# A change to a kernel

A Trainium2 kernel in Tile. Each change is traced through the code before it is run; then its result is given, and at the end why.

## The inputs

From the reference program:

~~~python
D_MODEL = 2048
BATCH = 1
SEQ = 256
DEPTH = 1
GLA_HEADS = 4
GLA_KEY_DIM = D_MODEL // 2
GLA_VAL_DIM = D_MODEL
GLA_HEAD_K = GLA_KEY_DIM // GLA_HEADS
GLA_HEAD_V = GLA_VAL_DIM // GLA_HEADS
GK_RANK = 16
GATE_LOGIT_NORMALIZER = 16.0
GLA_CHUNK = 64
DIFF_HEAD_DIM = 64
DIFF_HEADS = D_MODEL // (2 * DIFF_HEAD_DIM)
DIFF_QK_DIM = DIFF_HEADS * 2 * DIFF_HEAD_DIM
DIFF_VAL_DIM = DIFF_HEADS * 2 * DIFF_HEAD_DIM
Q_BLOCK = 128
SPLIT_SIZES = (
    GLA_KEY_DIM,
    GLA_KEY_DIM,
    GLA_VAL_DIM,
    GLA_VAL_DIM,
    GK_RANK,
    DIFF_QK_DIM,
    DIFF_QK_DIM,
    DIFF_VAL_DIM,
    DIFF_VAL_DIM,
    D_MODEL,
    D_MODEL,
)
N_IN = 4 * GLA_KEY_DIM // 2 + 2 * GLA_VAL_DIM + GK_RANK + 2 * DIFF_QK_DIM + 2 * DIFF_VAL_DIM + 2 * D_MODEL
EPS = 1e-6
kernel_name = "gla_diffattn_gated_hybrid"
_drawn_inputs = setup_inputs
def setup_inputs(seed: int = 0) -> dict:
    key = jax.random.key(seed)
    ks = jax.random.split(key, 13)
    f32 = jnp.float32
    x = jax.random.normal(ks[0], (BATCH, SEQ, D_MODEL), f32)
    pre_norm_g = 1.0 + 0.02 * jax.random.normal(ks[1], (DEPTH, D_MODEL), f32)
    post_norm_g = 1.0 + 0.02 * jax.random.normal(ks[2], (DEPTH, D_MODEL), f32)
    w_in = jax.random.normal(ks[3], (DEPTH, D_MODEL, N_IN), f32) * D_MODEL ** -0.5
    gla_gk_w2 = jax.random.normal(ks[4], (DEPTH, GK_RANK, GLA_KEY_DIM), f32) * GK_RANK ** -0.5
    gla_gk_b = 0.1 * jax.random.normal(ks[5], (DEPTH, GLA_KEY_DIM), f32)
    gla_norm_g = 1.0 + 0.02 * jax.random.normal(ks[6], (DEPTH, GLA_HEAD_V), f32)
    diff_lambda = 0.1 * jax.random.normal(ks[7], (DEPTH, 4, DIFF_HEAD_DIM), f32)
    diff_norm_g = 1.0 + 0.02 * jax.random.normal(ks[8], (DEPTH, 2 * DIFF_HEAD_DIM), f32)
    w_branch_a = jax.random.normal(ks[9], (DEPTH, GLA_VAL_DIM, D_MODEL), f32) * GLA_VAL_DIM ** -0.5
    w_branch_b = jax.random.normal(ks[10], (DEPTH, DIFF_VAL_DIM, D_MODEL), f32) * DIFF_VAL_DIM ** -0.5
    w_out = jax.random.normal(ks[11], (DEPTH, D_MODEL, D_MODEL), f32) * D_MODEL ** -0.5
    return {"x": x, "pre_norm_g": pre_norm_g, "post_norm_g": post_norm_g, "w_in": w_in,
            "gla_gk_w2": gla_gk_w2, "gla_gk_b": gla_gk_b, "gla_norm_g": gla_norm_g,
            "diff_lambda": diff_lambda, "diff_norm_g": diff_norm_g,
            "w_branch_a": w_branch_a, "w_branch_b": w_branch_b, "w_out": w_out}
def setup_inputs(seed=0):
    import zlib
    import numpy as np
    out = dict(_drawn_inputs(seed))
    spreads = {}
    factors = {}
    for name, (base, spread) in spreads.items():
        noise = np.random.default_rng([zlib.crc32(name.encode()), seed]).standard_normal(out[name].shape)
        drawn = base * np.exp(spread * noise) if base else spread * noise
        out[name] = __import__('jax').numpy.asarray(drawn.astype(out[name].dtype))
    for name, factor in factors.items():
        out[name] = (out[name] * factor).astype(out[name].dtype)
    return out
~~~

## The kernel

This version passes the check below. Parts that the changes do not touch are left out, as marked.

~~~python
from contextlib import ExitStack
import concourse.bass as bass
from concourse import mybir
from concourse._compat import with_exitstack
F32 = mybir.dt.float32
F32R = mybir.dt.float32r
BF16 = mybir.dt.bfloat16
U8 = mybir.dt.uint8
AF = mybir.ActivationFunctionType
ALU = mybir.AluOpType
AX = mybir.AxisListType
P = 128
D = 2048
S = 256
KT = D // P
EPS = 1e-6
LAM_INIT = 0.2
LEVELS = (1, 2, 4, 8, 16, 32, 64)
VG = (416, 416, 416, 416, 400)
RANK = 16
AHEAD = 3
PHASE_AHEAD = 4
LANES = 3
X_LOADS = {0: (2, 2), 1: (4, 4), 2: (8, 4), 3: (12, 4)}
ROWS = {"two": 2, "tok": 4, "chan": KT}
WARM = 10
PRODUCTS = (1, 3, 2, 5, 6, 7, 4)
SETS = 10
MERGE = (0, 1, 6, 7)
GLA_GATES = (8, 9)
LEAD = 11
LINKS = {(3, 1): ("a", 0), (2, 0): ("a", 1), (7, 1): ("b", 0), (4, 0): ("b", 1)}
RAWS_AT = ((4, 1, 0), (2, 0, 1), (5, 1, 0))
PAIRS = [(g, pair) for g in range(4) for pair in range(2)]
EARLY = 3
PARTNERED = ((2, 1), (5, 1), (6, 0), (6, 1), (7, 0), (7, 1))
MORE_PARTNERS = ((0, 1, 0), (0, 1, 1), (0, 3, 1), (0, 5, 0))
SPILL_AT = (3, 0, 0)
PACE = {"linear": 1.5, "pairs": 1.75}
BIG = 18
MORE = 16
BRIDGE = 512
PUT_OFF = 6
LATE = (1, 5, 3, 6, 2, 7, 4)
LATE_COLS = ((0, 512), (1536, 1024))
LATE_ORDER = ".....p.p..pp.p.pp.p.p.pp.p.pp" ".pp.pp.p.pp.p.p.pp.p.pp"
BRANCH_COLS = (512, 0)
BRANCH_ORDER = ".p.p.p.p.pp.pp.pp.p.p.p..p"
HALF_SETS = ("ys0", "os0", "os1")
PARTS = ((0, 768, 0), (1024, 1664, 1), (1664, 2048, 0), (768, 1024, 1))
ENDS = ((0, 256, 0), (256, 768, 0), (1536, 2048, 0), (768, 1024, 0))
TURNED = (1024, 1536)
def chunk_plan():
    plan = [("v0", "two", "w_in", [(6144, RANK), (2048, 2 * VG[0] - RANK)])]
    at = 2 * VG[0] - RANK
    for g, n in enumerate(VG[2:]):
        plan.append((f"v{g + 2}", "tok", "w_in", [(2048 + at, n)]))
        at += n
    for hf in range(2):
        for name, base in (("k", 1024), ("q", 0)):
            for c in range(4):
                plan.append((f"{name}{hf}{c}", "chan", "w_in", [(base + 512 * hf + P * c, P)]))
    o = 6144 + RANK
    for s in range(2):
        plan.append((f"set{s}", "set", "w_in", [(o + 10240 + 1024 * s, 1024)]))
    for s in range(2, 6):
        plan.append((f"set{s}", "set", "w_in", [(o + base + 512 * (s - 2), 512) for base in (4096, 6144)]))
    for s in range(2):
        plan.append((f"set{s + 6}", "set", "w_in", [(o + 8192 + 1024 * s, 1024)]))
    for i, s in enumerate(GLA_GATES):
        plan.append((f"set{s}", "set", "w_in", [(4096 + 1024 * i, 1024)]))
    for g in range(4):
        for c in range(4):
            for n, name in enumerate(("dq", "dk")):
                plan.append((f"{name}{g}{c}", "chan", "w_in", [(o + 2048 * n + 512 * g + P * c, P)]))
        for br in range(2):
# ... lines 77 to 83 left out
def tiles_of(n, kind):
    if kind == "set":
        return [(8 * i + 4 * t, 4, 512 * j, 512) for i in range(2) for j in range(2) for t in range(2)]
    if kind == "half":
        return [(4 * i, 4, 512 * j, 512) for i in range(2) for j in range(2)]
    if kind == "late":
        return [(r, 4, 0, n) for r in (8, 12)]
    return [(r, ROWS[kind], 0, n) for r in range(0, KT, ROWS[kind])]
def phase_steps():
    keys = ["v4"] + [f"{name}{hf}{c}" for hf in range(2) for name in ("k", "q") for c in range(4)]
    keys += [f"{name}{g}{c}" for g, pair in PAIRS[:EARLY] for name in ("dq", "dk") for c in (2 * pair, 2 * pair + 1)]
    other = [(key, r, h) for key in keys for r in range(4 if key == "v4" else 1) for h in range(2)]
    slots = [(s, prod, t) for s in range(SETS) for prod in PRODUCTS for t in range(2)]
    mixed = []
    for slot in slots:
        mixed += [("set", *slot, h) for h in range(2)]
        s, prod, t = slot
        for _ in range(((prod, t) in PARTNERED) + (slot in MORE_PARTNERS)):
            mixed.append(other.pop(0))
    return mixed + other
def half_set_steps(name):
    steps = []
    for prod in LATE:
        r = {1: 0, 2: 2}.get(prod)
        steps += [("part", name, prod, h) if r is None else (name, r, h) for h in range(2)]
    return steps
def branch_steps():
    plain = [("y03", r, h) for r in (2, 3) for h in range(2)]
    plain += [(f"y1{g}", r, h) for g in range(2) for r in range(2) for h in range(2)]
    parts = half_set_steps("ys0")
    return [(plain, parts)[n == "p"].pop(0) for n in BRANCH_ORDER]
def late_steps():
    plain = [(f"y1{g}", r, h) for g in (2, 3) for r in range(4) for h in range(2)]
    plain += [(f"o{g}", r, h) for r in range(2) for g in range(2) for h in range(2)]
    parts = half_set_steps("os0") + half_set_steps("os1")
    return [(plain, parts)[n == "p"].pop(0) for n in LATE_ORDER]
@with_exitstack
def hybrid_kernel(ctx: ExitStack, tc, xt, xn, preg, postg, w, w2, gkb, glag, lamv, diffg, ident_d, causal_d, lmask_d, out):
    nc = tc.nc
    pe, act, dve, pool, sp = nc.tensor, nc.scalar, nc.vector, nc.gpsimd, nc.sync
    const = ctx.enter_context(tc.tile_pool(name="const", bufs=1))
    wpool = ctx.enter_context(tc.tile_pool(name="wpool", bufs=3))
    big = ctx.enter_context(tc.tile_pool(name="big", bufs=BIG))
    dram = ctx.enter_context(tc.tile_pool(name="dram", bufs=1, space=bass.MemoryType.DRAM))
    psum = ctx.enter_context(tc.tile_pool(name="psum", bufs=4, space=bass.MemoryType.PSUM))
    joint = ExitStack()
    blocks = joint.enter_context(tc.tile_pool(name="blocks", bufs=2))
    pools = [joint.enter_context(tc.tile_pool(name="first", bufs=2))]
    count = [0]
    def u(shape, name, dtype=F32):
        count[0] += 1
        return big.tile(shape, dtype, tag="u", name=f"{name}_{count[0]}")
    def u2(shape, name, dtype=F32):
        count[0] += 1
        return pools[1].tile(shape, dtype, tag="u2", name=f"{name}_{count[0]}")
    def sm(shape, name, dtype=F32, bufs=2):
        count[0] += 1
        return pools[0].tile(shape, dtype, tag=name, name=f"{name}_{count[0]}", bufs=bufs)
    def t2(shape, name):
        count[0] += 1
        return pools[0].tile(shape, F32, tag="t2", name=f"{name}_{count[0]}", bufs=4 if len(pools) == 1 else 12)
    def spill(t, name):
        count[0] += 1
        d = dram.tile(list(t.shape), t.dtype, name=f"{name}_{count[0]}")
        tc.keep_in_program_order(pool.dma_start(d, t))
        return d
    def fetch(d, name, make, queue=pool):
        t = make(list(d.shape), name, d.dtype)
        tc.keep_in_program_order(queue.dma_start(t, d))
        return t
    def ps(tag):
        count[0] += 1
        return psum.tile([P, 512], F32, tag=tag, name=f"{tag}_{count[0]}")
    def f32(ap):
        return ap.bitcast(F32)
    at = {}
    off = 0
    for key, kind, _, cols in chunk_plan():
        at[key] = []
        for _, rows, _, n in tiles_of(sum(c for _, c in cols), kind):
            at[key].append((off, rows * n))
            off += P * rows * n
    def halves_of(*keys):
        return [(key, r, h) for key in keys for r in range(len(at[key])) for h in range(2)]
    def heads_order(pairs):
        return halves_of(*(f"{name}{g}{c}" for g, pair in pairs for name in ("dq", "dk") for c in (2 * pair, 2 * pair + 1)))
    seq = halves_of("v0", "v2", "v3") + phase_steps()
    seq += heads_order(PAIRS[EARLY:]) + halves_of(*(f"y0{g}" for g in range(4)))[:-4]
    seq += branch_steps() + late_steps() + halves_of("o2", "o3")
# ... lines 173 to 176 left out
    def weights(key, r):
        a, size = at[key][r]
        return w[a : a + P * size].rearrange("(p n) -> p n", p=P), size
    def block(s, i, t):
        return weights(f"set{s}", 2 * i + t)[0]
    def link(s, name, t):
        count[0] += 1
        c = blocks.tile([P, 2048], F32, tag="chain", name=f"{name}_{count[0]}", bufs=6)
        i = (pool if s else sp).dma_start(c, block(s, {"a": 0, "b": 3}[name], t))
        if s:
            tc.keep_in_program_order(i)
        chain[s, name, t] = c
# ... lines 189 to 207 left out
        def accumulate(name, i):
            tc.keep_in_program_order(pool.dma_start(chain[s, name, i][:, c], block(s, 1, i)[:, c], accum_op=ALU.add))
# ... lines 210 to 220 left out
    def part_link(s, name, make=u2):
        first, second = {"b": (3, None), "f": (3, 1), "e": (1, 0)}[name]
        for h in range(2):
            c = slice(1024 * h, 1024 * h + 1024)
            t = chain[s, name, h] = make([P, 1024], f"part_{name}")
            tc.keep_in_program_order(sp.dma_start(t, weights(s, first)[0][:, c]))
            if second is not None:
                tc.keep_in_program_order(pool.dma_start(t, weights(s, second)[0][:, c], accum_op=ALU.add))
# ... lines 229 to 239 left out
    def part_follow(e):
        if e[0] == "part" and e[2] == 5:
            s, h, other = e[1], e[3], chain[e[1], "b", e[3]]
        elif e[0] in HALF_SETS and e[1] == 2:
            s, h = e[0], e[2]
            other = raws[e[0], 2][:, 1024 * h : 1024 * h + 1024]
        else:
            return
        t = chain[s, "e", h]
        dve.tensor_tensor(out=t, in0=t, in1=other, op=ALU.add)
    def load(j):
# ... lines 251 to 254 left out
        if key == "v3" and r == 0:
            for i in range(2):
                link(0, "a", i)
        count[0] += 1
        alive[0] += 1
        raw = raws[key, r] = wpool.tile([P, 2048], F32, tag="raw", name=f"raw_{count[0]}")
# ... lines 261 to 267 left out
    def emit_plain(j, key, r, h):
        n = at[key][r][1] // 2
        if key == "v0":
            if j:
                prep_x(j)
            if 6 <= j < 14:
                square_x(j - 6)
        alive[0] -= h
        return raws[key, r][:, n * h : n * h + n]
    loaded = [0]
    joint_loads = [False]
    joined_stage = [0]
    alive = [0]
    def load_next(done):
        j = max(loaded[0], done)
        while j < len(seq) and not (len(seq[j]) == 3 and seq[j][2] == 0):
            j += 1
        if j < len(seq) and alive[0] < 3:
            load(j)
            loaded[0] = j + 1
    def emit_half():
        j = emitted[0]
        emitted[0] += 1
        e = seq[j]
        while loaded[0] < min(j + 2, len(seq)):
            if len(seq[loaded[0]]) == 3 and seq[loaded[0]][2] == 0:
                load(loaded[0])
            loaded[0] += 1
        joined = e[0] == "set"
        for link_ in part_links.get(e, ()):
            part_link(*link_)
        if e[0] == "part":
            r = chain[e[1], {3: "b", 7: "f"}.get(e[2], "e"), e[3]]
        else:
            r = emit_set(*e[1:]) if joined else emit_plain(j, *e)
        n = r.shape[1]
        if e[0] in ("o2", "o3") and j + 1 < len(seq):
            make = u if e == ("o3", 1, 0) else u2
            hi_t, lo_t = make([P, 1024], "keep", F32R), make([P, 1024], "keep", F32R)
        elif joined_stage[0] and (j - joined_stage[0]) % 4 == 3:
            hi_t, lo_t = u([P, 1024], "hi", F32R), u([P, 1024], "lo", F32R)
        else:
            hi_t = wpool.tile([P, 1024], F32R, tag="hi", name=f"hi_{j}")
            lo_t = wpool.tile([P, 1024], F32R, tag="lo", name=f"lo_{j}")
        fine = 2 if j < 2 else 1
        cuts = [(n * i // fine, n * (i + 1) // fine) for i in range(fine)]
        if j == 0:
            prep_x(0)
            a, b = cuts[0]
            tc.keep_in_program_order(dve.tensor_copy(hi_t[:, a:b], r[:, a:b]))
            a, b = cuts[1]
            tc.keep_in_program_order(act.activation(hi_t[:, a:b], r[:, a:b], AF.Copy))
        for a, b in cuts:
            if j:
                act.activation(hi_t[:, a:b], r[:, a:b], AF.Copy)
            dve.tensor_tensor(out=lo_t[:, a:b], in0=r[:, a:b], in1=f32(hi_t[:, a:b]), op=ALU.subtract)
        if joined:
            follow_set(*e[1:])
        part_follow(e)
        ready[j] = (e, hi_t, lo_t)
    used = [0]
    def take(key):
        j = used[0]
        used[0] += 1
        while emitted[0] < min(j + 1 + (PHASE_AHEAD if joined_stage[0] else AHEAD), len(seq)):
            emit_half()
        e, hi, lo = ready.pop(j)
        assert key in (e, e[0]), (e, key)
        return hi, lo
    xs = [u([P, 2, 2, S], "xs", F32R) for _ in range(8)]
    preg_s = const.tile([P, KT], F32, name="preg_s")
    xraw = [u([P, 4, S], "xraw") for _ in range(4)]
    def load_x(kt, n, queue=sp):
        tc.keep_in_program_order(queue.dma_start(xraw[kt // 4][:, kt % 4 : kt % 4 + n, :], xt[:, kt : kt + n, :]))
    tc.keep_in_program_order(act.dma_start(preg_s, preg))
    load_x(0, 2)
    act.preload_act_table_set("natural_log_exp_and_others")
    def x_ops(kt):
        return xs[kt // 2][:, kt % 2, 0, :], xs[kt // 2][:, kt % 2, 1, :]
    def prep_x(kt):
        i, j = kt // 4, kt % 4
        src = xraw[i][:, j, :]
        g = preg_s[:, kt : kt + 1]
        hi, lo = x_ops(kt)
        for i in (
            act.activation(hi, src, AF.Copy, scale=g),
            dve.scalar_tensor_tensor(out=lo, in0=src, scalar=g, in1=f32(hi), op0=ALU.mult, op1=ALU.subtract),
        ):
            if kt < 2:
                tc.keep_in_program_order(i)
    ssum = t2([P, 512], "ssum")
    def square_x(i):
        src = xraw[i // 2][:, 2 * (i % 2) : 2 * (i % 2) + 2, :].rearrange("p a t -> p (a t)")
        t = t2([P, 512], "xsq") if i else ssum
        tc.keep_in_program_order(act.activation(t, src, AF.Square))
        if i:
            dve.tensor_tensor(out=ssum, in0=ssum, in1=t, op=ALU.add)
    ident = const.tile([P, P], F32, name="ident")
    causal = const.tile([P, 3, P], F32, name="causal")
    lmask = const.tile([P, len(LEVELS) + 2, S], U8, name="lmask")
    gkb_s = const.tile([P, 8], F32, name="gkb_s")
    glag_s = const.tile([P, 4], F32, name="glag_s")
    diffg_s = const.tile([P, 1], F32, name="diffg_s")
    lam_s = sm([P, 4, 64], "lam_s", bufs=1)
    w2_tile = [blocks.tile([P, 8, P], F32, tag="s2h", name="w2_raw", bufs=1).rearrange("p a t -> p (a t)")]
# ... lines 373 to 388 left out
    ones = const.tile([P, P], F32, name="ones")
# ... lines 390 to 393 left out
    for _ in range(WARM):
        pe.matmul(warm[:, :BRIDGE], ones_b[:, :P], ones_b, start=True, stop=True)
    rstd = const.tile([P, 2], F32, name="rstd")
    half_rstd = const.tile([P, 2], F32, name="half_rstd")
    minus_half = const.tile([P, 2], F32, name="minus_half")
    minus_rstd = const.tile([P, 2], F32, name="minus_rstd")
    const.tile([P, 22], F32, name="margin")
    rstd_bc = const.tile([P, S], F32, name="rstd_bc")
    neg_lam = const.tile([P, 1], F32, name="neg_lam")
    neg_scale = const.tile([P, 2, 2], F32, name="neg_scale")
    score_scale = const.tile([P, 2], F32, name="score_scale")
    gla_eps = const.tile([P, 2], F32, name="gla_eps")
    neg_diffg = const.tile([P, 1], F32, name="neg_diffg")
    neg_half = const.tile([P, 8], F32, name="neg_half")
    pool.memset(neg_half, -0.5)
    def rsqrt(dst, src):
        pool.tensor_tensor(out=dst, in0=src, in1=neg_half[:, : src.free_size()], op=ALU.pow)
# ... lines 411 to 426 left out
    def norm_row():
        bank = ps("bg")
        for b in range(2):
            diag = sm([P, P], "diag")
            dve.tensor_scalar(out=diag, in0=ident, scalar1=rstd[:, b : b + 1], scalar2=None, op0=ALU.mult)
            pe.matmul(bank[:, P * b : P * b + P], ones, diag, start=True, stop=True)
        dve.tensor_copy(rstd_bc, bank[:, :S])
    def lam():
        late = tc.keep_in_program_order
        prod = sm([P, 2, 64], "lamp", bufs=1)
        for i in range(2):
            late(dve.tensor_tensor(out=prod[:, i, :], in0=lam_s[:, 2 * i, :], in1=lam_s[:, 2 * i + 1, :], op=ALU.mult))
        dots = sm([P, 2], "lamd", bufs=1)
        dve.tensor_reduce(out=dots, in_=prod, op=ALU.add, axis=AX.X)
        late(act.activation(dots, dots, AF.Exp))
        dve.tensor_scalar(out=neg_lam, in0=dots[:, 1:2], scalar1=dots[:, 0:1], scalar2=-LAM_INIT, op0=ALU.subtract, op1=ALU.add)
        dve.tensor_scalar(out=diffg_s, in0=diffg_s, scalar1=1.0 - LAM_INIT, scalar2=None, op0=ALU.mult)
        dve.tensor_scalar(out=neg_diffg, in0=diffg_s, scalar1=-1.0, scalar2=None, op0=ALU.mult)
    def x_pair(kt):
        return xs[kt // 2][:, kt % 2].rearrange("p i t -> p (i t)")
    tasks = []
    ts, heads = {}, {}
    DONE = object()
    done = set()
    latest = [None]
    eager = set()
    def advance(some):
        with tc.issue_after(latest[0]):
            for task in some:
                r = next(task, DONE)
                (eager.add if r == "go" else eager.discard)(task)
                if r is DONE:
                    tasks.remove(task)
    def pump(n=1):
        advance(tasks[:n])
    def pump_eager():
        advance([task for task in tasks[:2] if task in eager])
    beat = [0.0]
    def tick(part):
        if pinned[0] or not ts:
            return
        beat[0] += part
        pace = PACE["pairs" if "out" in done else "linear"]
        if beat[0] > pace - 0.01:
            beat[0] -= pace
            pump(LANES)
    def product(out, pairs, first, last, **kw):
        for n, (lhs, rhs) in enumerate(pairs):
            i = pe.matmul(out, lhs, rhs, start=first and n == 0, stop=last and n == len(pairs) - 1, **kw)
        return i.ins
# ... lines 477 to 496 left out
    def mm(*args, **kw):
        i = pe.matmul(*args, **kw)
        return tc.keep_in_program_order(i) if pinned[0] else i
    def half_tile(banks, n, q, ops, hi, lo, begin=0):
        for w, parts in ((hi, (0, 1)), (lo, (0,))):
            for j in range(2):
                kt = 2 * q + j
                a = ops(kt)
                for b in range(2):
                    for part in parts:
                        first, last = kt == begin and w is hi and part == 0, kt == KT - 1 and w is lo
                        i = mm(banks[b][:, :n], a[part][:, P * b : P * b + P], w[:, n * j : n * j + n], start=first, stop=last)
            latest[0] = i.ins
            tick(2 / 3 if w is hi else 1 / 3)
    def token_major(key, n, ops, step=1, upto=KT // 2):
        banks = [ps("mm"), ps("mm")]
        for q in range(upto):
            half_tile(banks, n, q, ops, *take(key))
            if not ts:
                pump(step)
        return banks
# ... lines 518 to 532 left out
    def channel_major(key):
        o = ps("mm")
        for h in range(2):
            half_channel(o, h, *take(key))
        return o[:, :S], o[:, S:]
    def gate(bank, b, dst):
        act.activation(dst, bank, AF.Silu, scale=rstd[:, b : b + 1])
    def split_out(bank, hi, lo, gain):
        act.activation(hi, bank, AF.Copy, scale=gain)
        dve.scalar_tensor_tensor(out=lo, in0=bank, scalar=gain, in1=f32(hi), op0=ALU.mult, op1=ALU.subtract)
    vh, vl = [None] * 4, [None] * 4
    vspill = [None] * 4
    lr = const.tile([P, 2, P], F32, name="lr")
    pool.memset(lr, 0.0)
    ones_r = const.tile([P, P], F32R, name="ones_r")
    def lend(tag, name, dtype=F32):
        count[0] += 1
        return blocks.tile([P, 8, P], dtype, tag=tag, name=f"{name}_{count[0]}", bufs=1).rearrange("p a t -> p (a t)")
    def forget_gate():
        w2_raw = w2_tile[0]
        w2_s = lend("s2l", "w2_s", F32R)
        top = lend("r3h", "w2h", F32R)
        r = slice(64, P)
        late = tc.keep_in_program_order
        late(act.activation(w2_s[:64, :], w2_raw[:64, :], AF.Copy))
        late(act.activation(top[r, :], w2_raw[r, :], AF.Copy))
        late(dve.tensor_tensor(out=w2_s[r, :], in0=w2_raw[r, :], in1=f32(top[r, :]), op=ALU.subtract))
        yield
        bank = ps("bg")
        for b in range(2):
            pe.transpose(bank[:, P * b : P * b + P], lr[:, b, :], ident)
        top = t2([P, 512], "lrh").bitcast(F32R)
        lrt = sm([P, S], "lrt", F32R, bufs=1)
        act.activation(top[:, :S], bank[:, :S], AF.Copy)
        for i in (0, 64):
            act.activation(lrt[i : i + 32, :], bank[i : i + 32, :S], AF.Copy)
            r = slice(i + 32, i + 64)
            dve.tensor_tensor(out=lrt[r, :], in0=bank[r, :S], in1=f32(top[r, :S]), op=ALU.subtract)
        yield
        gp.extend(u([P, 2, 4, P], "gp") for _ in range(2))
        for hf in range(2):
            for c in range(2):
                bank = ps("bg")
                for i in range(2):
                    ct = 4 * hf + 2 * c + i
                    o = bank[:, S * i : S * i + S]
                    pe.matmul(o, w2_s[:, P * ct : P * ct + P], lrt, start=True, stop=True)
                for i in range(2):
                    ct = 4 * hf + 2 * c + i
                    act.activation(gp[hf][:, :, 2 * c + i, :], bank[:, S * i : S * i + S].rearrange("p (b t) -> p b t", b=2), AF.Identity, bias=gkb_s[:, ct : ct + 1])
            yield
        e = [lend(tag, "e") for tag in ("r3h", "r3l")]
        z = [t.rearrange("p b c t -> p (b c t)") for t in gp]
        for hf in range(2):
            act.activation(e[hf], z[hf], AF.Abs)
            yield
            act.activation(e[hf], e[hf], AF.Exp, scale=-1.0)
            yield
        for hf in range(2):
            act.activation(e[hf], e[hf], AF.Ln, bias=1.0)
            yield
            dve.scalar_tensor_tensor(out=z[hf], in0=z[hf], scalar=0.0, in1=e[hf], op0=ALU.min, op1=ALU.subtract)
        gp[:] = [spill(t, "gp") for t in gp]
        done.add("gate")
    gp = []
    def evacuate(start, banks, n, lo):
        c0 = start
        while lo < n:
            h, c = c0 // 512, c0 % 512
            m = min(n - lo, 512 - c)
            if c == 0:
                vh[h], vl[h] = u([P, 2, 512], "vh", F32R), u([P, 2, 512], "vl", F32R)
            for b in range(2):
                src, r = banks[b][:, lo : lo + m], rstd[:, b : b + 1]
                hi = vh[h][:, b, c : c + m]
                act.activation(hi, src, AF.Copy, scale=r)
# ... lines 609 to 613 left out
    def first_groups(banks):
        for g in range(2):
            evacuate(VG[0] * g - RANK * g, banks[g], VG[0], RANK * (1 - g))
            if g == 0:
                for b in range(2):
                    for i in range(4):
                        act.activation(lr[:, b, 32 * i : 32 * i + RANK], banks[0][b][:, :RANK], AF.Copy, scale=rstd[:, b : b + 1])
    sums = {}
    put_off = []
    def sum_operands():
# ... lines 624 to 629 left out
        for n in range(2):
            count[0] += 1
            temps.append(blocks.tile([P, 2, 8, P], F32, tag="chain", name=f"temp_{count[0]}", bufs=6))
        r1, s2, s4 = (temps[n // 2][:, n % 2] for n in range(3))
        def part(i, j, q):
            return xraw[2 * j + q][:, :, P * i : P * i + P]
        def rows(t, q):
            return t[:, 4 * q : 4 * q + 4]
        def split(name, t):
            hi, lo = (blocks.tile([P, 8, P], F32R, tag=f"{name}{e}", name=f"{name}{e}", bufs=1) for e in "hl")
            act.activation(hi, t, AF.Copy)
            dve.tensor_tensor(out=lo, in0=t, in1=f32(hi), op=ALU.subtract)
            sums[name] = hi, lo
# ... lines 643 to 653 left out
        def last_sum():
            r3 = temps[1][:, 1]
            for q in range(2):
                dve.tensor_tensor(out=rows(r3, q), in0=part(0, 0, q), in1=part(1, 0, q), op=ALU.subtract)
            split("r3", r3)
        put_off.append(last_sum)
    def late():
        norm_row()
        yield
        lam()
        yield
# ... lines 665 to 676 left out
    def head_part(t, o, o2, scaled):
        act.activation(t, o2, AF.Copy)
        dve.tensor_tensor(out=t, in0=o, in1=t, op=ALU.add)
        if scaled:
            dve.tensor_tensor(out=t, in0=t, in1=rstd_bc, op=ALU.mult)
    def split_spill(t):
        hi = t2([P, 2, S], "dh")
        act.activation(hi.bitcast(F32R), t, AF.Copy)
        dve.tensor_tensor(out=t, in0=t, in1=hi, op=ALU.subtract)
        return spill(hi, "dh"), spill(t, "dl")
    def others():
# ... lines 688 to 694 left out
        for hf in range(2):
            for name in ("k", "q"):
                part = u([P, 2, 4, P], name)
                for c in range(4):
                    o = ps("bg")
                    for h in range(2):
                        half_channel(o, h, *take(f"{name}{hf}{c}"))
                        if h:
# ... lines 703 to 708 left out
                            if c == 3:
                                ts[name, hf] = spill(part, name)
                        yield
        for g, pair in PAIRS[:EARLY]:
# ... lines 713 to 723 left out
    def operand(prod, kt):
        if prod in (1, 2, 4):
            i, j = {1: (0, 0), 2: (0, 1), 4: (1, 1)}[prod]
            return [t[:, P * i : P * i + P] for t in x_ops(8 * j + kt)]
        return [t[:, kt, :] for t in sums[{3: "s4", 5: "r1", 6: "s2", 7: "r3"}[prod]]]
    owed = []
    def settle_owed():
        while owed:
            n, t, name = owed.pop(0)
            gspill[n] = spill(t, name)
# ... lines 734 to 738 left out
        def right_done(b):
            dst = halves["r"][:, b, :]
            if s in MERGE:
                act.activation(dst, dst, AF.Tanh, scale=minus_half[:, b : b + 1])
            else:
                act.activation(dst, dst, AF.Silu, scale=minus_rstd[:, b : b + 1])
        def left_done(b, src):
            if s in MERGE:
                act.activation(halves["l"][:, b, :], src, AF.Tanh, scale=half_rstd[:, b : b + 1])
            elif s in GLA_GATES:
                gate(src, b, halves["l"][:, b, :])
            else:
                act.activation(halves["l"][:, b, :], src, AF.Copy, scale=rstd[:, b : b + 1])
# ... lines 752 to 773 left out
                        elif prod in (1, 5):
                            kept[prod] = t2([P, 512], f"p{prod}")
                            act.activation(kept[prod], out, AF.Copy)
                        if prod == 5:
                            kept[3] = t2([P, 512], "p35")
                            dve.tensor_tensor(out=kept[3], in0=bank[3], in1=kept[5], op=ALU.add)
                        if prod == 6:
                            halves["r"] = u([P, 2, 512], "gr")
                            with tc.high_priority(offset=100):
                                dve.tensor_tensor(out=halves["r"][:, 0, :], in0=x, in1=kept[3], op=ALU.add)
                            right_done(0)
                        if prod == 2:
                            halves["l"] = u([P, 2, 512], "gl")
                            if not seeded:
                                dve.tensor_tensor(out=halves["l"][:, 0, :], in0=out, in1=kept[1], op=ALU.add)
                            left_done(0, out if seeded else halves["l"][:, 0, :])
                        if prod == 7:
                            with tc.high_priority(offset=100):
                                dve.tensor_tensor(out=halves["r"][:, 1, :], in0=x, in1=kept[5], op=ALU.add)
                            right_done(1)
                            owed.append((2 * s + 1, halves["r"], "gr"))
                        if prod == 4:
                            left_done(1, x)
                            owed.append((2 * s, halves["l"], "gl"))
                            if s + 1 == SETS:
                                settle_owed()
                    yield
    sets = (step for s in range(SETS) for step in block_products(s))
    rest = others()
    pinned[0] = joint_loads[0] = True
    joined_stage[0] = emitted[0]
    fetched = []
    for n, step in enumerate(phase_steps()):
        if n == PUT_OFF:
            put_off.pop()()
        if step == ("set", SETS - 1, 7, 1, 0):
            for hf in range(2):
                fetched.append([fetch(ts[name, hf], name, u) for name in ("q", "k")])
                gp[hf] = fetch(gp[hf], "gp", u)
        next(sets if step[0] == "set" else rest)
    for gen in (sets, rest):
        assert next(gen, DONE) is DONE
    pinned[0] = joint_loads[0] = False
    joined_stage[0] = 0
    joint.close()
    more = ctx.enter_context(tc.tile_pool(name="more", bufs=MORE))
    pools[:] = ctx.enter_context(tc.tile_pool(name="small", bufs=2)), more
    att = [None, None]
    def view(t, off, *dims):
        base = t[:, 0:1] if len(t.shape) == 2 else t.rearrange("p a b c -> p (a b c)")[:, 0:1]
        return bass.AP(base.tensor, base.offset + off, [list(base.ap[0])] + [list(d) for d in dims])
    def gla_scores(hf):
        q, k = fetched[hf]
        if hf:
            yield
        pre = gp[hf]
        aall = u2([P, 3, 2, P], "att")
        a = aall[:, :2]
        ah, al = u2([P, 3, 2, P], "ath", F32R), u2([P, 3, 2, P], "atl", F32R)
        att[hf] = ah, al
        flat3 = "p a h t -> p (a h t)"
        es, eh, el = aall.rearrange(flat3), ah.rearrange(flat3), al.rearrange(flat3)
        pairs = "p (g i t) -> p g i t"
        def add_pairs(dst, src, n):
            dst = dst.rearrange("p (g t) -> p g t", t=n)
            src = src.rearrange(pairs, i=2, t=n)
            dve.tensor_tensor(out=dst, in0=src[:, :, 0, :], in1=src[:, :, 1, :], op=ALU.add)
        flat4 = "p b c t -> p (b c t)"
        own = u2([P, 2, 4, P], "own")
        dve.tensor_tensor(out=own, in0=q, in1=k, op=ALU.mult)
        add_pairs(es[:, :512], own.rearrange(flat4), P)
        decay = u2([P, 1024], "decay")
        act.activation(decay, pre.rearrange(flat4), AF.Exp, scale=1.0 / 16.0)
        yield
        dve.tensor_tensor(out=q, in0=q, in1=decay.rearrange("p (b c t) -> p b c t", b=2, c=4), op=ALU.mult)
        total = pre.rearrange(flat4)
        yield
        for n, m in enumerate(LEVELS):
            segs = 256 // m
# ... lines 853 to 904 left out
    for hf in range(2):
        tasks.append(gla_scores(hf))
    oah, oal = [None] * 4, [None] * 4
    def gla_out():
        back = {}
        def bring(n):
            back[n] = [fetch(d, "vback", u) for d in vspill[n]]
        def weigh(n):
            hf, h = n // 2, n % 2
# ... lines 914 to 931 left out
        def turn_heads(hf, j):
            bank = ps("bg")
            for h in range(2):
                for b in range(2):
                    pe.transpose(bank[:, P * (2 * h + b) : P * (2 * h + b) + P], gates[2 * hf + h][:, b, P * j : P * j + P], ident)
            i = 2 * hf + j // 2
            hi = oah[i][:, j % 2].rearrange("p h t -> p (h t)")
            lo = oal[i][:, j % 2].rearrange("p h t -> p (h t)")
            split_out(bank, hi, lo, glag_s[:, j : j + 1])
# ... lines 941 to 963 left out
    def place(t, d, m, h):
        tc.keep_in_program_order(sp.dma_start(f32(t[64 * h : 64 * h + 64, m]), d[64 * m : 64 * m + 64]))
    scoring = {}
    waiting = [(g, pair) for g in range(4) for pair in range(2)]
    def diff_lane(n):
# ... lines 969 to 979 left out
        def ask():
            if waiting:
                ahead.append(waiting.pop(0))
                missing.extend(("q", "kh", "kl"))
        def arrive():
            if not missing or (*ahead[0], "dk") not in heads:
# ... lines 986 to 1022 left out
        def combine(w):
            z, prob = w["z"], w["prob"]
            c = sm([P, 2], "c", bufs=2)
            dve.reciprocal(out=c, in_=z[:, 2:4])
            dve.scalar_tensor_tensor(out=c, in0=z[:, 0:2], scalar=neg_lam, in1=c, op0=ALU.mult, op1=ALU.mult)
            for b in range(2):
                lo, up = cuts[b]
                dve.scalar_tensor_tensor(out=prob[0][:, lo:up], in0=prob[1][:, lo:up], scalar=c[:, b : b + 1], in1=prob[0][:, lo:up], op0=ALU.mult, op1=ALU.add)
        def turned(w):
            bank = ps("bg")
            for i in range(3):
                pe.transpose(bank[:, P * i : P * i + P], w["prob"][0][:, P * i : P * i + P], ident)
            w["wt"] = w["prob"][1]
            act.activation(w["wt"], bank[:, :384], AF.Copy)
# ... lines 1037 to 1057 left out
        def scaled(w):
            for b in range(2):
                act.activation(w["out"][:, b, :], w["out"][:, b, :], AF.Copy, scale=w["scale"][:, b : b + 1])
# ... lines 1061 to 1099 left out
        while ahead:
# ... lines 1101 to 1114 left out
            if g not in values:
                values[g] = [fetch(gspill[2 * g + 4 + i], name, u, sp) for i, name in enumerate(("dv", "ub"))]
            yield
            scores(two)
# ... lines 1119 to 1135 left out
    tasks.append(gla_out())
    tasks.extend(diff_lane(n) for n in range(2))
    def half_sums(copies, to):
        one, two = copies
        a11, a21, a12, a22 = (t[:, :, P * i : P * i + P] for t in (one, two) for i in range(2))
        def split(name, t):
            hi, lo = (t2([P, 4, P], f"{name}{x}") for x in "hl")
            to[name] = hi.bitcast(F32R), lo.bitcast(F32R)
            act.activation(to[name][0], t, AF.Copy)
            dve.tensor_tensor(out=to[name][1], in0=t, in1=hi, op=ALU.subtract)
# ... lines 1146 to 1156 left out
    for n in range(4):
        gates.append(fetch(gspill[2 * GLA_GATES[0] + n], "ua", u2))
    def diff_heads(g, pair):
        for name in ("dq", "dk"):
            t = t2([P, 2, S], name)
            for c in range(2):
                head_part(t[:, c, :], *channel_major(f"{name}{g}{2 * pair + c}"), name == "dk")
            heads[g, pair, name] = split_spill(t)
    def a_ops(kt):
        h, j = kt // 4, kt % 4
        i = 2 * (h // 2) + j // 2
        return oah[i][:, j % 2, h % 2, :], oal[i][:, j % 2, h % 2, :]
    def b_ops(kt):
        return obh[kt // 4][:, kt % 4, :], obl[kt // 4][:, kt % 4, :]
# ... lines 1171 to 1176 left out
    def first_merged(g, banks):
        for b in range(2):
            t = parts_a[g][:, b, :]
            with tc.high_priority(offset=100):
                dve.scalar_tensor_tensor(out=t, in0=t, scalar=1.0, in1=banks[b], op0=ALU.add, op1=ALU.mult)
    for g in range(4):
        parts_a.append(fetch(m0[g], "part", u))
        banks = token_major(f"y0{g}", 512, a_ops, LANES, 4 if g == 3 else 8)
        if g < 3:
            first_merged(g, banks)
    gb = []
    def settle(q):
        while not {("pair", q // 2, pair) for pair in range(2)} <= done:
            pump(LANES)
# ... lines 1191 to 1194 left out
        for _ in range({0: 3}.get(g, 2)):
# ... lines 1196 to 1213 left out
    def merged(g, banks):
        for b in range(2):
            t, src = gb[g][:, b, :], banks[b]
            if g < 2:
                src = ycell(b, g)
                dve.tensor_tensor(out=src, in0=banks[b], in1=src, op=ALU.add if 512 * g == BRANCH_COLS[0] else ALU.subtract)
            dve.scalar_tensor_tensor(out=t, in0=t, scalar=1.0, in1=src, op0=ALU.add, op1=ALU.mult)
            dve.tensor_tensor(out=t, in0=t, in1=parts_a[g][:, b, :], op=ALU.add)
        tasks.append(turn(g))
    yc = []
    def ycell(b, g):
        return yc[b][:, 512 * g : 512 * g + 512]
    pg, xres, yg = [], [], {}
    def m_ops(kt):
        return mh[kt // 4][:, kt % 4, :], ml[kt // 4][:, kt % 4, :]
    def cell(b, g):
        if (b, g // 2) not in yg:
            yg[b, g // 2] = u([P, 1024], "yg")
        return yg[b, g // 2][:, 512 * (g % 2) : 512 * (g % 2) + 512]
    ssq = sm([P, 2, 5], "ossq", bufs=1)
    def left(g):
        return any(512 * g == cols[0] for cols in LATE_COLS)
    def square(b, bank, n, i):
        junk = sm([P, 512], "junk", BF16, bufs=1)
        act.activation(junk[:, :n], bank, AF.Square, accum_out=ssq[:, b, i : i + 1])
    def total(b, g, bank, i=None):
        t = cell(b, g)
        tc.keep_in_program_order(dve.tensor_tensor(out=t, in0=bank, in1=t, op=ALU.add if left(g) else ALU.subtract))
        if i is not None:
            square(b, t, 512, i)
            gain(b, t, 512 * g, 512)
        return t
    def gain(b, src, lo, n):
        c = slice(lo % 1024, lo % 1024 + n)
        return dve.tensor_tensor(out=yg[b, lo // 1024][:, c], in0=src, in1=pg[lo // 1024][:, c], op=ALU.mult)
    def subtotal(b, parts):
        r = sm([P, 1], "or", bufs=2)
        dve.tensor_reduce(out=r, in_=ssq[:, b, :parts], op=ALU.add, axis=AX.X)
        dve.tensor_scalar(out=r, in0=r, scalar1=1.0 / D, scalar2=EPS, op0=ALU.mult, op1=ALU.add)
        return r
    def root(b, bank, n, r):
        junk = sm([P, 512], "junk", BF16, bufs=1)
        last = sm([P, 1], "olast", bufs=2)
        act.activation(junk[:, :n], bank, AF.Square, accum_out=last)
        tc.keep_in_program_order(dve.scalar_tensor_tensor(out=r, in0=last, scalar=1.0 / D, in1=r, op0=ALU.mult, op1=ALU.add))
        rsqrt(r, r)
    def send(b, r, parts):
        for lo, up, queue in parts:
            c = slice(lo % 1024, lo % 1024 + up - lo)
            t, x = yg[b, lo // 1024][:, c], xres[b][lo // 1024][:, c]
            tc.keep_in_program_order(dve.scalar_tensor_tensor(out=t, in0=t, scalar=r, in1=x, op0=ALU.mult, op1=ALU.add))
            (sp, act)[queue].dma_start(out[P * b : P * b + P, lo:up], t)
    def half_operand(ops, to, prod, kt):
        if prod in (1, 2, 4):
            i, j = {1: (0, 0), 2: (0, 1), 4: (1, 1)}[prod]
            return [t[:, P * i : P * i + P] for t in ops(4 * j + kt)]
        name = {3: "s4", 5: "r1", 6: "s2", 7: "r3"}[prod]
        while name not in to:
            pump(LANES)
        return [t[:, kt, :] for t in to[name]]
    held = {}
    def half_set(s, ops, to, place, cols):
        x, y, z = ps("bg"), None, None
        left_g, right_g = (c // 512 for c in cols)
        kept = {}
        for prod in LATE:
            if prod == 5:
                y = ps("bg")
            if prod == 2:
                z = ps("bg")
            out = {5: y, 3: y, 2: z}.get(prod, x)
            for h in range(2):
                r = {1: 0, 2: 2}.get(prod)
                hi, lo = take(("part", s, prod, h) if r is None else (s, r, h))
                for w, parts in ((hi, (0, 1)), (lo, (0,))):
                    for j in range(2):
                        kt = 2 * h + j
                        a = half_operand(ops, to, prod, kt)
                        for part in parts:
                            first = prod in (1, 5, 2) and kt == 0 and w is hi and part == 0
                            last = kt == 3 and w is lo
                            i = mm(out, a[part], w[:, 512 * j : 512 * j + 512], start=first, stop=last, skip_group_check=True)
                latest[0] = i.ins
                if h:
                    if prod in (1, 5, 3):
                        kept[prod] = t2([P, 512], f"p{prod}")
                        act.activation(kept[prod], out, AF.Copy)
                    if prod == 6:
                        with tc.high_priority(offset=100):
                            dve.tensor_tensor(out=place(0, right_g), in0=x, in1=kept[3], op=ALU.add)
                    if prod == 2:
                        dve.tensor_tensor(out=place(0, left_g), in0=z, in1=kept[1], op=ALU.add)
                    if prod == 7:
                        with tc.high_priority(offset=100):
                            dve.tensor_tensor(out=place(1, right_g), in0=x, in1=kept[5], op=ALU.add)
                    if prod == 4:
                        if s != "os1":
                            act.activation(place(1, left_g), x, AF.Copy)
                        else:
                            held["x"] = x
                            act.activation(cell(1, left_g)[:, :256], x[:, :256], AF.Copy)
                yield
    def late_plain():
        for g in (2, 3):
            banks = [ps("mm"), ps("mm")]
            for q in range(8):
                half_tile(banks, 512, q, b_ops, *take(f"y1{g}"))
                if g == 2 and q == 3:
                    for i in (2, 3):
                        gb.append(fetch(gspill[i], "gateb", u))
                if put_off and q == 0:
                    put_off.pop()()
                if q == 7 and g == 2:
                    put_off.append(lambda banks=banks: merged(2, banks))
                elif q == 7:
                    merged(g, banks)
                yield
        pg.extend(u([P, 1024], "pg") for _ in range(2))
        for i in range(2):
            sp.dma_start(pg[i], postg[1024 * i : 1024 * i + 1024].partition_broadcast(P))
        pairs = [[ps("mm"), ps("mm")] for _ in range(2)]
        for r in range(2):
            for g in range(2):
                for h in range(2):
                    half_tile(pairs[g], 512, 4 + 2 * r + h, m_ops, *take(f"o{g}"), begin=8)
                    if r and h:
                        for b in range(2):
                            total(b, g, pairs[g][b], g)
                    yield
    def branch_plain(banks):
        for q in range(4, 8):
            half_tile(banks, 512, q, a_ops, *take("y03"))
            yield
        first_merged(3, banks)
        for g in range(2):
            banks = [ps("mm"), ps("mm")]
            for q in range(4, 8):
                settle(q)
                half_tile(banks, 512, q, b_ops, *take(f"y1{g}"), begin=8)
                if g == 0 and q == 5:
                    for i in range(2):
                        gb.append(fetch(gspill[i], "gateb", u))
                whole.append(banks) if q == 7 else None
                yield
    whole = []
    yc.extend(u([P, 1024], "yc") for _ in range(2))
    parts, plain = half_set("ys0", b_ops, ob_sums, ycell, BRANCH_COLS), branch_plain(banks)
    pinned[0] = True
    for n, step in enumerate(branch_steps()):
        next(parts if step[0] in ("part", "ys0") else plain)
        if step == ("part", "ys0", 7, 1):
            merged(0, whole[0])
        if n % 3 == 2 or {"lane0", "lane1"} <= done:
            pump(LANES if len(tasks) > 1 else 1)
    pinned[0] = False
    for gen in (parts, plain):
        assert next(gen, DONE) is DONE
    merged(1, whole[1])
    def late_sums():
        while not {("turn", 0), ("turn", 1)} <= done:
            yield
        yield from half_sums(turned_f32, late)
    tasks.append(late_sums())
    parts = (step for s in range(2) for step in half_set(f"os{s}", m_ops, late, cell, LATE_COLS[s]))
    plain = late_plain()
    pinned[0] = True
    for step in late_steps():
        if step[0] in ("part", *HALF_SETS):
            next(parts)
        else:
            next(plain)
            pump(1 if ("turn", 1) in done else 2)
    pinned[0] = False
    for gen in (parts, plain):
        assert next(gen, DONE) is DONE
    while tasks:
        pump()
    kept = {2: [], 3: []}
    for g in (2, 3):
        bank = ps("mm")
        for q in range(4, 8):
            kept[g].append(take(f"o{g}"))
# ... lines 1396 to 1446 left out
def kernel(**inputs):
# ... lines 1448 to 1457 left out
    for _, kind, src, cols in chunk_plan():
        m = np.concatenate([mats[src][:, c : c + n] for c, n in cols], axis=1)
        t = m.reshape(KT, P, m.shape[1]).transpose(1, 0, 2)
        for r, rows, c, n in tiles_of(m.shape[1], kind):
            pieces.append(np.ascontiguousarray(t[:, r : r + rows, c : c + n]).reshape(-1))
    w = np.concatenate(pieces)
# ... lines 1464 to 1467 left out
    for n, m in enumerate(LEVELS):
        for b in range(2):
            for c, t in enumerate(t for t in range(P) if (t // m) % 2 == 1 - b):
                ok = i // m == t // m + (1 if b else -1)
                for h in range(2):
                    lmask[:, n, 128 * b + 64 * h + c] = ok
    eye = np.eye(P, dtype=f)
    for r in range(2):
        lmask[:, len(LEVELS) + r] = np.concatenate([eye, eye], axis=1)
    arrays = {
# ... lines 1478 to 1486 left out
        "diffg": np.ascontiguousarray(a["diff_norm_g"][0].reshape(P, 1)),
        "ident": np.eye(P, dtype=f),
        "causal": causal,
        "lmask": lmask,
    }
    nc = bacc.Bacc("TRN2", target_bir_lowering=False, num_devices=1, dynamic_dma_scratch_size=4096)
    args = [nc.dram_tensor(f"in_{n}_dram", v.shape, mybir.dt.from_np(v.dtype), kind="ExternalInput").ap() for n, v in arrays.items()]
    args.append(nc.dram_tensor("out_0_dram", (S, D), F32, kind="ExternalOutput").ap())
# ... lines 1495 to 1499 left out
~~~

## The check

Each version is built for the chip and then run in the instruction-level simulator with its race detector on. The run must end, and the outputs must be finite and agree with the reference within bounds. A version can fail by a data race, a semaphore race, a deadlock, NaN or inf, wrong values, a read of memory that it has not written, or a refusal by the build. The simulator fills memory that was never written with NaN and refuses most reads of bytes that still belong to an earlier tile. Tile gives a tile its slot at its first write; tiles of one tag take their slots in the order in which the code first writes them, while other ready work may be reordered; a deadlock over slots is found when the kernel is built.

## Change 1, to the kernel above

~~~diff
--- before.py
+++ after.py
@@ -37,7 +37,8 @@
 MORE_PARTNERS = ((0, 1, 0), (0, 1, 1), (0, 3, 1), (0, 5, 0))
 SPILL_AT = (3, 0, 0)
 PACE = {"linear": 1.5, "pairs": 1.75}
-BIG = 18
+BIG = 16
+SPARE = 2
 MORE = 16
 BRIDGE = 512
 PUT_OFF = 6
@@ -124,6 +125,7 @@
     const = ctx.enter_context(tc.tile_pool(name="const", bufs=1))
     wpool = ctx.enter_context(tc.tile_pool(name="wpool", bufs=3))
     big = ctx.enter_context(tc.tile_pool(name="big", bufs=BIG))
+    spare = ctx.enter_context(tc.tile_pool(name="spare", bufs=SPARE))
     dram = ctx.enter_context(tc.tile_pool(name="dram", bufs=1, space=bass.MemoryType.DRAM))
     psum = ctx.enter_context(tc.tile_pool(name="psum", bufs=4, space=bass.MemoryType.PSUM))
     joint = ExitStack()
@@ -133,6 +135,9 @@
     def u(shape, name, dtype=F32):
         count[0] += 1
         return big.tile(shape, dtype, tag="u", name=f"{name}_{count[0]}")
+    def u3(shape, name, dtype=F32):
+        count[0] += 1
+        return spare.tile(shape, dtype, tag="u3", name=f"{name}_{count[0]}")
     def u2(shape, name, dtype=F32):
         count[0] += 1
         return pools[1].tile(shape, dtype, tag="u2", name=f"{name}_{count[0]}")
@@ -305,7 +310,7 @@
             make = u if e == ("o3", 1, 0) else u2
             hi_t, lo_t = make([P, 1024], "keep", F32R), make([P, 1024], "keep", F32R)
         elif joined_stage[0] and (j - joined_stage[0]) % 4 == 3:
-            hi_t, lo_t = u([P, 1024], "hi", F32R), u([P, 1024], "lo", F32R)
+            hi_t, lo_t = u3([P, 1024], "hi", F32R), u3([P, 1024], "lo", F32R)
         else:
             hi_t = wpool.tile([P, 1024], F32R, tag="hi", name=f"hi_{j}")
             lo_t = wpool.tile([P, 1024], F32R, tag="lo", name=f"lo_{j}")
@@ -569,7 +574,7 @@
             r = slice(i + 32, i + 64)
             dve.tensor_tensor(out=lrt[r, :], in0=bank[r, :S], in1=f32(top[r, :S]), op=ALU.subtract)
         yield
-        gp.extend(u([P, 2, 4, P], "gp") for _ in range(2))
+        gp.extend(u3([P, 2, 4, P], "gp") for _ in range(2))
         for hf in range(2):
             for c in range(2):
                 bank = ps("bg")
@@ -807,12 +812,12 @@
         if n == PUT_OFF:
             put_off.pop()()
         if step == ("set", SETS - 1, 7, 1, 0):
-            for hf in range(2):
-                fetched.append([fetch(ts[name, hf], name, u) for name in ("q", "k")])
-                gp[hf] = fetch(gp[hf], "gp", u)
+            fetched.append([fetch(ts[name, 0], name, u) for name in ("q", "k")])
         next(sets if step[0] == "set" else rest)
     for gen in (sets, rest):
         assert next(gen, DONE) is DONE
+    gp[:] = [fetch(t, "gp", u3) for t in gp]
+    fetched.append([fetch(ts[name, 1], name, u) for name in ("q", "k")])
     pinned[0] = joint_loads[0] = False
     joined_stage[0] = 0
     joint.close()
@@ -1356,7 +1361,7 @@
                 whole.append(banks) if q == 7 else None
                 yield
     whole = []
-    yc.extend(u([P, 1024], "yc") for _ in range(2))
+    yc.extend(u3([P, 1024], "yc") for _ in range(2))
     parts, plain = half_set("ys0", b_ops, ob_sums, ycell, BRANCH_COLS), branch_plain(banks)
     pinned[0] = True
     for n, step in enumerate(branch_steps()):
~~~

### Trace

1. The diff, in order.
 - `BIG` goes from 18 to 16 and `SPARE = 2` is new: tag `u` loses two slots.
 - Pool `spare` opens after `big`, `bufs=2`; helper `u3` makes tiles of tag `u3` in it.
 - `emit_half`: every fourth half of the joined stage takes `hi`/`lo` from `u3` instead of `u`.
 - `forget_gate`: the two `gp` tiles [P, 2, 4, P] come from `u3`.
 - Phase loop: at set 9, product 7, only q and k of `hf` 0 are fetched. After both generators end, both `gp` are fetched in `u3`, then q and k of `hf` 1 in `u`.
 - The two `yc` tiles come from `u3`. No bank or matmul index changes.

2. Space. A `u` tile is [P, 1024] fp32, 4096 bytes per partition. Before: 18 × 4096 = 73728. After: 16 × 4096 + 2 × 4096 = 73728. Every `u3` tile (`hi`, `lo`, `gp`, `yc`) also has 1024 fp32 elements, so the slot size is 4096. Both pools are entered on `ctx` before `joint`, so the later stack keeps its nesting. The total does not grow.

3. Order of `u3` tiles in code: two `gp` from `forget_gate`, then `hi`/`lo` pairs through the joined stage, two fetched `gp`, two `yc`. Can the first pair get slots? The old `gp` tiles are released by `gp[:] = [spill(t, "gp") for t in gp]`, inside the same generator. The old loop already fetched from `gp[hf]` as a DRAM tile in the phase, and `e` borrows `r3h`/`r3l`, which `last_sum` needs at step 6. In the phase `tick` returns at once on `pinned[0]`. The generator's code therefore appears to precede the phase, though the line starting it is left out.

4. Cadence of the pairs. Let U be the first index used in the phase. Before it, `AHEAD` = 3 has emitted through U+2, so `joined_stage[0]` = U+3. The test `% 4 == 3` picks U+6, U+10, U+14 and so on. When `take` serves j = U+6, `PHASE_AHEAD` = 4 emits up to U+10 before the matmuls of U+6 appear in code. Two slots hold one pair, so `hi` of U+10 must wait for the matmuls of U+6. Is that a cycle?

5. Compare the ordinary halves: `wpool` has three `hi` and three `lo` slots, and three of every four halves use it. U+7, U+8, U+9 fill them, and U+11 needs the slot of U+7, four back: the same distance. The matmuls of U+6 read only their own `hi`/`lo`, operands and a bank. The activation for U+10 is not kept in program order, so it can wait while PE work goes on. Any `follow_set` work behind it has the same distance for U+11 and U+7. The pair loses slack but closes no loop in the printed lines.

6. End of the phase. Length: ten sets × 7 × 2 × 2 = 280; `v4` 8, sixteen k/q keys 32, twelve head keys 24, making 64. Total 344. The last `take` is U+343 and emits through U+347. U+346 has residue 3 (346 - 3 = 343, 343 mod 4 = 3), so a pair in `u3` belongs to a half used only after the phase. Both `gp` fetches need that pair's slots.

7. Can the matmuls of U+346 be stuck behind the `gp` fetch? After the phase `seq` starts with `heads_order(PAIRS[EARLY:])`, pair (1, 1): `dq12` takes U+344 and U+345, `dq13` takes U+346 and U+347. `diff_heads` runs `channel_major` for both before `split_spill`. U+346 needs its operands, already emitted, `xs`, and an `mm` bank; tag `mm` has four, so the second channel need not wait for the first channel's evacuation. `pinned[0]` is False, so `mm` adds no order.

8. The fetches go on the Pool queue, kept in program order, so q and k of `hf` 1, the `ua` fetches and later spills stand behind `gp`. Does U+346 need any of them? Its `dq` spill follows `dq13` in code. Loads for its weights are already emitted. Work from `gla_scores` may wait on `pre`, and even a `t2` tile first written there could hold back `head_part`, but the second bank still lets U+346 run. The tasks' work on TensorE is issued after `latest[0]`, an earlier matmul. The order is U+346, then `gp`, then the rest: a delay, not a cycle.

9. Names and readers. `gla_scores` reads `q, k = fetched[hf]` and `pre = gp[hf]`. `fetched[0]` is appended in the loop, `fetched[1]` after it, and both tasks are appended later still. `ts["q", 1]` and `ts["k", 1]` are set in `others`, which has ended. The comprehension over `gp` reads the DRAM tiles before replacing the list. No index shifts.

10. Tag `u` in the first phase steps, not counting tiles made in lines left out: `xs` 8, `xraw` 4, open `vh[3]`, `vl[3]` 2, making 14. On that count the old 18 also carried one or two `hi`/`lo` pairs, leaving at most 2; the new 16 leaves 2. `xraw` is last read by `last_sum` at step 6, before the first `gr`. Before the phase: 8 + 4 + two open heads 4 = 16, where the old code had `gp` on top, 18. Spills inside `evacuate` are partly left out, but the room without `gp` is the same.

11. Tag `u` near the phase end: `xs` 8, `gl` and `gr` of set 9, possibly two of set 8, q and k of `hf` 0: 14. `gl` and `gr` are made at products 2 and 6, before the fetch at product 7. `settle_owed` spills them before q and k of `hf` 1. Afterwards: 8 + 4 = 12 of 16, against 14 of 18 with `gp`. Four slots remain for `vback`, `dv` and `ub` in both versions.

12. `yc`. The fetched `gp` tiles end with `gla_scores`, which `gla_out` and the `y0` products follow, so the two `yc` slots come free before `ys0` writes `place(0, left_g)`. That write is a VectorE add into SBUF, one PSUM bank and one SBUF operand: legal. In the branch stage `yc` took two of 18; now the other 16 serve the rest, an equal count.

13. Late in the kernel, the places where `u` really shrinks are between the end of `gla_scores` and `yc`, and after `merged(1, ...)`. There `u3` is idle and `u` has 16. Printed late users are `yg` 4, `pg` 2, `gb` and `parts_a` for g 2 and 3, and the `keep` pair for `("o3", 1, 0)`. The first eight `mh`/`ml` tiles, the turned copies and `xres` are made in lines left out. With `mh`/`ml` in `u`, `yg`, `pg` and `keep`, the sum is 8 + 4 + 2 + 2 = 16. Further tiles of this tag would have to rely on some of these, besides `gb` and `parts_a`, ending first. The total cannot be formed from the printed lines, so the question stays open.

14. Races. All new reuse is through Tile tiles whose releases depend on all accessors, DMAs included. Spilled DRAM tiles are written before the later fetch through tracked accesses. Nothing addresses the slots by hand except `view`, which takes its base from the tile itself.

15. Weighing. Space, names and values close. The riskiest new access is the `gp` fetch into slots of U+346; it closes on `channel_major(f"{name}{g}{2 * pair + c}")` running before `split_spill`, with four `mm` banks. The remaining risk is a deadlock over the 16 `u` slots late in the kernel, which no printed line establishes. The forecast is a pass, with deadlock as the alternative.

Verdict before the run: it passes the check (chance of passing: 66 in 100).

### Result

The version passed the check. It also gave the right result on a Trainium2 chip.

## Why change 1 passed

A near version deadlocked:

~~~text
DeadlockException: Deadlock detected!
Tile hi_536_5707 (needed by I-5709, InstActivation from kernel.py::327) is waiting for a slot of tag 'u3' of pool 'spare' (bufs=2); all of that tag's slots are held by gp_531_5687, gp_534_5693.
Tile raw_570_5925 (needed by I-5926, InstDMACopy from kernel.py::268) is waiting for a slot of tag 'raw' of pool 'wpool' (bufs=3); all of that tag's slots are held by raw_541_5759, raw_544_5781, raw_559_5863.
Tile hi_381_5865 (needed by I-5867, InstActivation from kernel.py::327) is waiting for a slot of tag 'hi' of pool 'wpool' (bufs=3); all of that tag's slots are held by hi_375_5719, hi_379_5783, hi_380_5832.
[cut]
~~~

From that version to this one:

~~~diff
--- before.py
+++ after.py
@@ -813,10 +813,10 @@
             put_off.pop()()
         if step == ("set", SETS - 1, 7, 1, 0):
-            for hf in range(2):
-                fetched.append([fetch(ts[name, hf], name, u) for name in ("q", "k")])
-                gp[hf] = fetch(gp[hf], "gp", u3)
+            fetched.append([fetch(ts[name, 0], name, u) for name in ("q", "k")])
         next(sets if step[0] == "set" else rest)
     for gen in (sets, rest):
         assert next(gen, DONE) is DONE
+    gp[:] = [fetch(t, "gp", u3) for t in gp]
+    fetched.append([fetch(ts[name, 1], name, u) for name in ("q", "k")])
     pinned[0] = joint_loads[0] = False
     joined_stage[0] = 0
~~~

Tag `u3` has two slots, and Tile fills them in the order of first writes in the code. Here `gp[:] = [fetch(t, "gp", u3) for t in gp]` stands after the phase loop. Index U, the first half used in the phase, is 32 (16 + 8 + 8 halves of `v0`, `v2`, `v3`). The phase has 344 steps and `take` runs four ahead, so halves through U+347 = 379 are emitted. The last `u3` pair, half U+346 = 378, is therefore written before `gp`. `gp` waits only for the matmuls of that pair, which do not read `gp`.

The near version fetched `gp` at step 337, with halves through U+340 emitted. The pairs of U+342 = 374 and U+346 = 378 came later in the code. `gp` is released only after `gla_scores`, whose tasks are appended after the phase. The message shows this: `hi_536_5707` waits while `gp_531_5687` and `gp_534_5693` hold both slots. `hi_375_5719`, half U+343, stays held, likely behind the pinned matmuls of half 374.

The rule is the check's slot order plus the message; no skill page is needed. In the earlier kernel `gp` and the pairs shared the 18 slots of `u`, so two early `gp` tiles did not block a pair. The near version found its deadlock while building, so nothing reached a chip.

The trace in hindsight. The forecast was right. Step 6 decided it, with steps 7 and 8: the last pair is U+346, and `gp` follows it. Recounted: 280 + 8 + 32 + 24 = 344, and 343 mod 4 = 3. The trace never said what an earlier `gp` fetch would do, namely stand ahead of the pairs of U+342 and U+346, though its numbers gave that. Step 3's start of `forget_gate` before the phase and step 13's place for `mh`/`ml` rested on left-out lines. The build settles step 13's open doubt: 16 slots of `u` suffice in this schedule.

To carry over. When long-lived tiles are moved into a small tag shared with a rotating buffer, check that every remaining rotating tile, not only those already emitted ahead, is first written in the code before the long-lived ones, unless their last reader can run without it.
